# A change to a kernel

A Trainium2 kernel in Tile. Each change is traced through the code before it is run; then its result is given, and at the end why.

## The inputs

From the reference program:

~~~python
D_MODEL = 2048
BATCH = 1
SEQ = 256
DEPTH = 1
CHUNK = 64
EPS = 1e-6
A_HEAD_DIM = 64
A_WIDTH = D_MODEL // 2
A_HEADS = A_WIDTH // A_HEAD_DIM
A_LEFT_CHUNKS = 8
A_BAND = (A_LEFT_CHUNKS + 1) * CHUNK
MAX_REL = 128
N_REL = 2 * MAX_REL + 1
B_WIDTH = D_MODEL - A_WIDTH
B_GROUPS = 8
B_GROUP_DIM = B_WIDTH // B_GROUPS
B_BLOCK = 128
IN_WIDTH = 3 * A_WIDTH + 2 * B_WIDTH
D_FF = 5504
N_MOD = 9
kernel_name = "hybrid_chunk_attn_gmlp_macaron_block"
_first_inputs = setup_inputs
_narrow_inputs = setup_inputs
~~~

The reference program's inputs, by name, type and shape:

~~~text
x: float32 [1, 256, 2048]
c: float32 [1, 2048]
w_ada: float32 [1, 2048, 18432]
b_ada: float32 [1, 18432]
ffn1_pre_g: float32 [1, 2048]
ffn1_post_g: float32 [1, 2048]
ffn1_w_gu: float32 [1, 2048, 11008]
ffn1_w_down: float32 [1, 5504, 2048]
mix_pre_g: float32 [1, 2048]
mix_post_g: float32 [1, 2048]
w_in: float32 [1, 2048, 5120]
rel_bias: float32 [1, 16, 257]
ln_v_g: float32 [1, 1024]
ln_v_b: float32 [1, 1024]
w_s: float32 [1, 8, 128, 128]
b_s: float32 [1, 8, 128]
g_out_a: float32 [1, 1024]
g_out_b: float32 [1, 1024]
w_out: float32 [1, 2048, 2048]
ffn2_pre_g: float32 [1, 2048]
ffn2_post_g: float32 [1, 2048]
ffn2_w_gu: float32 [1, 2048, 11008]
ffn2_w_down: float32 [1, 5504, 2048]
~~~

## The kernel

This version passes the check below. Parts that the changes do not touch are left out, as marked.

~~~python
import math
from contextlib import ExitStack
import numpy as np
import concourse.bass as bass
import concourse.tile as tile
from concourse import mybir
from concourse.masks import make_identity
from concourse._compat import with_exitstack
F32 = mybir.dt.float32
F32R = mybir.dt.float32r
AF = mybir.ActivationFunctionType
ALU = mybir.AluOpType
AX = mybir.AxisListType
P = 128
D = 2048
KT = D // P
S = 256
NT = S // P
FF = 5504
AW = 1024
# ... lines 21 to 23 left out
CH = 512
CHUNKS = [(c, min(CH, FF - c)) for c in range(0, FF, CH)]
# ... lines 26 to 30 left out
V_GA, V_GB, V_BS = 96, 104, 112
V_N = 120
SH, SC, GT = (0, 3, 6), (1, 4, 7), (2, 5, 8)
@with_exitstack
def block_kernel(ctx: ExitStack, tc: tile.TileContext, a: dict, out: bass.AP):
    nc = tc.nc
    PSUM = bass.MemoryType.PSUM
    const = ctx.enter_context(tc.tile_pool(name="const", bufs=1))
    yp = ctx.enter_context(tc.tile_pool(name="yp", bufs=1))
    hp = ctx.enter_context(tc.tile_pool(name="hp", bufs=1))
    wraw = ctx.enter_context(tc.tile_pool(name="wraw", bufs=3))
    wsp = ctx.enter_context(tc.tile_pool(name="wsp", bufs=4))
    adap = ctx.enter_context(tc.tile_pool(name="adap", bufs=2))
    sm = ctx.enter_context(tc.tile_pool(name="sm", bufs=4))
    pmm = ctx.enter_context(tc.tile_pool(name="pmm", bufs=6, space=PSUM))
    ptr = ctx.enter_context(tc.tile_pool(name="ptr", bufs=2, space=PSUM))
    uid = [0]
    def nm(s):
        uid[0] += 1
        return f"{s}_{uid[0]}"
    dr = ctx.enter_context(tc.tile_pool(name="dr", bufs=1, space=bass.MemoryType.DRAM))
    x_dram = dr.tile([S, D], F32, tag="x1", name="x1")
    xs = ExitStack()
    xp = xs.enter_context(tc.tile_pool(name="xp1", bufs=1))
    def load_x(xp, src):
        res = [xp.tile([P, D], F32, tag=f"x{t}", name=nm(f"x{t}")) for t in range(NT)]
        for t in range(NT):
# ... lines 58 to 78 stand in the diff
        nc.tensor.matmul(ps, ah, wl, start=False, stop=False)
        nc.tensor.matmul(ps, al, wh, start=False, stop=stop)
    def load(src, off, n):
# ... lines 82 to 91 stand in the diff
    def rstd(ssq, n, width):
        tot = ssq
        if n > 1:
            tot = sm.tile([P, 1], F32, tag="tot", name=nm("tot"))
            nc.vector.tensor_reduce(tot, ssq, axis=AX.X, op=ALU.add)
        ms = sm.tile([P, 1], F32, tag="ms", name=nm("ms"))
        nc.vector.tensor_scalar(ms, tot, 1.0 / width, EPS, op0=ALU.mult, op1=ALU.add)
        r = sm.tile([P, 1], F32, tag="r", name=nm("r"), bufs=8)
        nc.gpsimd.tensor_tensor(r, ms, mhalf, op=ALU.pow)
        return r
    ada_queue = []
    def ada_block(m, kt):
        st = adap.tile([P, D], F32, tag="ada", name=nm("ada"))
        i = m * KT + kt
        nc.sync.dma_start(st, a["w_ada"][i * P:(i + 1) * P, :])
        nc.vector.tensor_tensor_reduce(
            out=st, in0=st, in1=c_bc, scale=1.0, scalar=bada[:, i:i + 1],
            op0=ALU.mult, op1=ALU.add, accum_out=mod[:, i:i + 1],
        )
    def gain(i, k0, k1):
        nc.vector.scalar_tensor_tensor(
            out=gmul[:, i * KT + k0:i * KT + k1], in0=mod[:, SC[i] * KT + k0:SC[i] * KT + k1],
            scalar=1.0, in1=vec[:, V_PRE[i] + k0:V_PRE[i] + k1], op0=ALU.add, op1=ALU.mult,
        )
    tick_acc = [0.0, 0.0]
    def tick():
        tick_acc[0] += tick_acc[1]
        while tick_acc[0] >= 1.0:
            tick_acc[0] -= 1.0
            if ada_queue:
                ada_block(*ada_queue.pop(0))
    def flush_ada():
        while ada_queue:
            ada_block(*ada_queue.pop(0))
    def gate(i, factor, gp):
        col = sm.tile([P, KT], F32, tag="gcol", name=nm("gcol"), bufs=1)
        nc.vector.scalar_tensor_tensor(
# ... lines 129 to 142 stand in the diff
                hp.tile([P, KT, S], F32R, tag="hlo", name=nm("hlo")))
    def split_act(h32, hi, lo):
        nc.scalar.copy(hi, h32)
        nc.vector.tensor_tensor(lo, h32, hi.bitcast(F32), op=ALU.subtract)
    def pre(i, x, t, ssq, h):
        hi, lo = h
        r = rstd(ssq, 4, D)
# ... lines 150 to 156 stand in the diff
            h32 = sm.tile([P, 4, P], F32, tag="h32", name=nm("h32"), bufs=2)
            for q in range(4):
                kt = 4 * j + q
                g1 = gmul[:, i * KT + kt:i * KT + kt + 1]
                s1 = mod[:, SH[i] * KT + kt:SH[i] * KT + kt + 1]
                if q % 2:
                    nc.scalar.activation(h32[:, q, :], ps[:, q, :], AF.Identity, bias=s1, scale=g1)
# ... lines 164 to 216 stand in the diff
                ah = ap_.tile([P, 4, P], F32R, tag=f"ah{t}", name=nm("ah"), bufs=2)
# ... lines 218 to 231 stand in the diff
                    k1 = min(nk, k0 + 2)
                    wh, wl = split(raw[:, k0 * CH:k1 * CH])
# ... lines 234 to 313 stand in the diff
        gain(0, kt, kt + 1)
        h32 = sm.tile([P, S], F32, tag="h32", name=nm("h32"), bufs=2)
# ... lines 316 to 340 stand in the diff
        ps = [[pmm.tile([P, CH], F32, tag="mm", name=nm("pj")) for _ in range(NT)] for _ in range(2)]
        for kt in range(0, KT, 2):
            raw = load(a["w_in"], win_off[0], 2048)
            win_off[0] += P * 2048
            tick()
            for q in range(2):
                wh, wl = split(raw[:, 1024 * q:1024 * (q + 1)])
                for b in range(2):
                    mv = (wh[:, b * CH:(b + 1) * CH], wl[:, b * CH:(b + 1) * CH])
                    for t in range(NT):
                        ts = slice(t * P, (t + 1) * P)
                        mm3(ps[b][t], (h[0][:, kt + q, ts], h[1][:, kt + q, ts]), mv, kt + q == 0, kt + q == KT - 1)
        return ps
    uv = [yp.tile([P, 2, AW], F32, tag=f"y{t}", name=nm("uv")) for t in range(NT)]
    with tc.tile_pool(name="bp", bufs=1) as bp:
        wst = bp.tile([P, GROUPS, P], F32, tag="wst", name="wst")
        nc.sync.dma_start(wst, a["w_s"])
        nc.gpsimd.memset(wst[64:128, :, 0:64], 0.0)
        lng = bp.tile([P, AW], F32, tag="lng", name="lng")
        nc.sync.dma_start(lng, a["ln_v_g"].partition_broadcast(P))
        lnb = bp.tile([P, AW], F32, tag="lnb", name="lnb")
        nc.sync.dma_start(lnb, a["ln_v_b"].partition_broadcast(P))
        ps = in_pair()
        for t in range(NT):
            v = uv[t][:, 1, :]
            for b in range(2):
                nc.scalar.activation(v[:, b * CH:(b + 1) * CH], ps[b][t], AF.Gelu)
            st = sm.tile([P, 2, 6], F32, tag="bst", name=nm("bst"), bufs=2)
            for b in range(2):
                nc.vector.bn_stats(st[:, b, :], v[:, b * CH:(b + 1) * CH])
            mv = sm.tile([P, 2], F32, tag="bmv", name=nm("bmv"), bufs=2)
            nc.vector.bn_aggr(mv, st)
            ve = sm.tile([P, 1], F32, tag="ms", name=nm("ve"))
            nc.vector.tensor_scalar(ve, mv[:, 1:2], EPS, None, op0=ALU.add)
            r = sm.tile([P, 1], F32, tag="r", name=nm("r"), bufs=8)
            nc.gpsimd.tensor_tensor(r, ve, mhalf, op=ALU.pow)
            nc.vector.tensor_scalar(v, v, mv[:, 0:1], r, op0=ALU.subtract, op1=ALU.mult)
            nc.vector.tensor_tensor(v, v, lng, op=ALU.mult)
            nc.vector.tensor_tensor(v, v, lnb, op=ALU.add)
        ps = in_pair()
        bsq = []
        for t in range(NT):
            u, v = uv[t][:, 0, :], uv[t][:, 1, :]
            for b in range(2):
                nc.scalar.activation(u[:, b * CH:(b + 1) * CH], ps[b][t], AF.Gelu)
            for j in range(2):
                zp = ptr.tile([P, 4, P], F32, tag="tr", name=nm("zp"))
                for q in range(4):
                    gi = 4 * j + q
                    nc.tensor.matmul(zp[:, q, :], wst[:, gi, :], v[:, gi * P:(gi + 1) * P], start=True, stop=True)
                for q in range(4):
                    gi = 4 * j + q
                    us = u[:, gi * P:(gi + 1) * P]
                    nc.vector.scalar_tensor_tensor(out=us, in0=zp[:, q, :], scalar=bt[:, gi:gi + 1], in1=us, op0=ALU.add, op1=ALU.mult)
# ... lines 395 to 400 stand in the diff
            nc.gpsimd.memset(kz[i][64:128, :, 0, :].bitcast(F32), 0.0)
            nc.gpsimd.memset(kz[i][0:64, :, 1, :].bitcast(F32), 0.0)
        oa = [at.tile([P, AW], F32, tag=f"oa{t}", name=f"oa{t}") for t in range(NT)]
        def load_bias(h0):
            bias = at.tile([P, 2, S], F32, tag="bias", name=nm("bias"), bufs=2)
            nc.sync.dma_start(bias, a["rel"][:, h0:h0 + 2, :])
            nc.gpsimd.memset(bias[0:64, :, S - 64:S], MASKED)
            return bias
        def qk_rows(ps, which, t, qt):
            row = at.tile([P, CH], F32, tag="row", name=nm("row"), bufs=2)
            ts = slice(t * P, (t + 1) * P)
            if which == 0:
                nc.scalar.mul(row, ps, 1.0 / math.sqrt(HD))
            else:
                nc.scalar.copy(row, ps)
            tp = ptr.tile([P, 4, P], F32, tag="tr", name=nm("qkt"))
            for q in range(4):
                nc.tensor.transpose(tp[:, q, :], row[:, q * P:(q + 1) * P], ident)
            if which == 0:
                nc.scalar.copy(qt[0][:, :, ts], tp)
                nc.vector.tensor_tensor(qt[1][:, :, ts], tp, qt[0][:, :, ts].bitcast(F32), op=ALU.subtract)
            else:
                for j in range(2):
                    ps_ = slice(64 * j, 64 * j + 64)
                    nc.scalar.copy(kz[0][ps_, :, j, ts], tp[ps_])
                    nc.vector.tensor_tensor(kz[1][ps_, :, j, ts], tp[ps_], kz[0][ps_, :, j, ts].bitcast(F32), op=ALU.subtract)
        def attend(gi, qt, vrow):
            for pr in range(4):
                bias = load_bias(gi * 8 + 2 * pr)
                for t in range(NT):
                    nk = P * (t + 1)
                    ts = slice(t * P, (t + 1) * P)
                    sp = pmm.tile([P, 2, S], F32, tag="mm", name=nm("sp"))
                    mm3(sp[:, :, :nk], (qt[0][:, pr, ts], qt[1][:, pr, ts]),
                        (kz[0][:, pr, :, :nk], kz[1][:, pr, :, :nk]), True, True)
                    sb = at.tile([P, 2, S], F32, tag="sb", name=nm("sb"), bufs=3)
                    mx = sm.tile([P, 2], F32, tag="mx", name=nm("mx"))
                    sumx = sm.tile([P, 2], F32, tag="sumx", name=nm("sumx"))
                    for j in range(2):
                        nc.vector.tensor_tensor_reduce(
                            out=sb[:, j, :nk], in0=sp[:, j, :nk], in1=bias[:, j, S - nk:S],
                            scale=-1.0, scalar=HUGE, op0=ALU.add, op1=ALU.min, accum_out=mx[:, j:j + 1],
                        )
                        nc.scalar.activation(sb[:, j, :nk], sb[:, j, :nk], AF.Exp, bias=mx[:, j:j + 1], scale=-1.0,
                                             accum_out=sumx[:, j:j + 1])
                    rs = sm.tile([P, 2], F32, tag="rs", name=nm("rs"))
                    nc.vector.reciprocal(rs, sumx)
                    pt = ptr.tile([P, 4, P], F32, tag="tr", name=nm("pt"))
                    nb = t + 1
                    for j in range(2):
                        for b in range(nb):
                            nc.tensor.transpose(pt[:, j * nb + b, :], sb[:, j, b * P:(b + 1) * P], ident)
                    pts = at.tile([P, 4, P], F32, tag="pts", name=nm("pts"), bufs=2)
                    nc.scalar.copy(pts[:, :2 * nb, :], pt[:, :2 * nb, :])
                    po = ptr.tile([P, 2, HD], F32, tag="tr", name=nm("po"))
                    for j in range(2):
                        hc = (2 * pr + j) * HD
                        for b in range(nb):
                            nc.tensor.matmul(po[:, j, :], pts[:, j * nb + b, :], vrow[b][:, hc:hc + HD],
                                             start=b == 0, stop=b == nb - 1)
                    for j in range(2):
                        hc = gi * CH + (2 * pr + j) * HD
                        nc.vector.tensor_scalar(oa[t][:, hc:hc + HD], po[:, j, :], rs[:, j:j + 1], None, op0=ALU.mult)
        def new_qt():
            return [at.tile([P, 4, S], F32R, tag=f"qt{i}", name=nm("qt")) for i in range(2)]
        def v_rows(ps):
            res = []
            for t in range(NT):
                vr = at.tile([P, CH], F32, tag=f"vr{t}", name=nm("vr"), bufs=2)
                nc.scalar.copy(vr, ps[t])
                res.append(vr)
            return res
# ... lines 473 to 475 left out
            qk_rows(pa[0][t], 0, t, qt)
        for t in range(NT):
            qk_rows(pa[1][t], 1, t, None)
        pb = in_pair()
        vr = [v_rows(pb[i]) for i in range(2)]
        attend(0, qt, vr[0])
        pc = in_pair()
        qt = new_qt()
        for t in range(NT):
            qk_rows(pc[0][t], 0, t, qt)
        for t in range(NT):
            qk_rows(pc[1][t], 1, t, None)
        m = new_h()
        def merge(rows, k0, vcol):
            for t in range(NT):
                ts = slice(t * P, (t + 1) * P)
                for j in range(2):
                    tp = ptr.tile([P, 4, P], F32, tag="tr", name=nm("mt"))
                    for q in range(4):
                        nc.tensor.transpose(tp[:, q, :], rows[t][:, (4 * j + q) * P:(4 * j + q + 1) * P], ident)
                    h32 = sm.tile([P, 4, P], F32, tag="h32", name=nm("h32"), bufs=2)
                    nc.vector.tensor_tensor(h32, tp, vec[:, vcol + 4 * j:vcol + 4 * j + 4].unsqueeze(2).to_broadcast([P, 4, P]), op=ALU.mult)
                    ks = slice(k0 + 4 * j, k0 + 4 * j + 4)
                    split_act(h32, m[0][:, ks, ts], m[1][:, ks, ts])
        merge([uv[t][:, 0, :] for t in range(NT)], 8, V_GB)
        rb = [rstd(bsq[t], 1, AW) for t in range(NT)]
# ... lines 502 to 529 stand in the diff
            for j in range(2):
                junk = sm.tile([P, CH], F32, tag="xn", name=nm("junk"), bufs=2)
                nc.scalar.activation(junk, oa[t][:, j * CH:(j + 1) * CH], AF.Square, accum_out=sq[:, j:j + 1])
# ... lines 533 to 579 stand in the diff
def _down(w):
# ... lines 581 to 587 stand in the diff
    return [np.stack([v[k + q, :, c, :] for q in range(2) for c in pr], axis=1)
            for pr in pairs for k in range(ks[0], ks[1], 2)]
def _cols(v):
    return np.asarray(v).reshape(-1, P).T
def kernel(**inputs):
    import concourse.bacc as _bacc
    import concourse.tile as _tile
    from concourse import mybir as _mybir
    from concourse.bass_utils import run_bass_kernel_spmd as _run
    w = {k: np.asarray(v) for k, v in inputs.items()}
    dist = np.clip(P + np.arange(P)[:, None] - np.arange(S)[None, :], -MAX_REL, MAX_REL) + MAX_REL
    arrays = {
        "x": w["x"][0],
        "c": w["c"][0],
        "w_ada": w["w_ada"][0].T,
        "b_ada": _cols(w["b_ada"][0]),
# ... lines 604 to 610 stand in the diff
        "ln_v_g": w["ln_v_g"][0],
# ... lines 612 to 618 stand in the diff
    feeds, args = {}, {}
    for name, v in arrays.items():
        v = np.ascontiguousarray(v)
        feeds[f"in_{name}_dram"] = v
        args[name] = nc.dram_tensor(f"in_{name}_dram", v.shape, _mybir.dt.from_np(v.dtype), kind="ExternalInput").ap()
    out = nc.dram_tensor("out_0_dram", (S, D), _mybir.dt.float32, kind="ExternalOutput").ap()
    with _tile.TileContext(nc) as tc:
        block_kernel(tc, args, out)
    r = _run(nc, [feeds], core_ids=[0])
    return r.results[0]["out_0_dram"].reshape(1, S, D)
~~~

## The check

Each version is built for the chip and then run in the instruction-level simulator with its race detector on. The run must end, and the outputs must be finite and agree with the reference within bounds. A version can fail by a data race, a semaphore race, a deadlock, NaN or inf, wrong values, a read of memory that it has not written, or a refusal by the build. The simulator fills memory that was never written with NaN and refuses most reads of bytes that still belong to an earlier tile. Tile gives a tile its slot at its first write; tiles of one tag take their slots in the order in which the code first writes them, while other ready work may be reordered; a deadlock over slots is found when the kernel is built. The race detector takes semaphore waits and drains, with what follows from them, as order. Queue order serves between TensorE's matmuls and transposes, except in the row-tile case below; on another engine it does not order a compute instruction's write after an earlier compute instruction's read, whatever the distance. It also counts as data races, when nothing orders them, two engines on one PSUM bank and 32-partition quadrant, reads included; two matmuls from different row tiles of one tiling mode into one bank and quadrant; and two Pool instructions in which different Q7 cores both read or both write the same 16 partitions, the cores being counted from each operand's start partition. A wait on an engine's compute instruction covers its earlier compute instructions. Most reads of SBUF or PSUM bytes last written under another tensor's name are refused, padding included.

## Change 1, to the kernel above

~~~diff
--- before.py
+++ after.py
@@ -58,21 +58,25 @@
             nc.sync.dma_start(res[t], src[t * P:(t + 1) * P, :])
         return res
     x = load_x(xp, a["x"])
+    c_row = yp.tile([P, D], F32, tag="y1", name="c_row")
+    nc.sync.dma_start(c_row[0:1, :], a["c"].unsqueeze(0))
     c_bc = const.tile([P, D], F32, tag="c_bc", name="c_bc")
-    nc.sync.dma_start(c_bc, a["c"].partition_broadcast(P))
     vec = const.tile([P, V_N], F32, tag="vec", name="vec")
     nc.sync.dma_start(vec, a["vec"])
     bada = const.tile([P, 9 * KT], F32, tag="bada", name="bada")
     nc.sync.dma_start(bada, a["b_ada"])
     ident = const.tile([P, P], F32, tag="ident", name="ident")
     make_identity(nc, ident)
-    ones = const.tile([P, P], F32, tag="ones", name="ones")
+    ones = sm.tile([KT, P], F32, tag="xn", name="ones", bufs=2)
     nc.gpsimd.memset(ones, 1.0)
     mhalf = const.tile([P, 1], F32, tag="mhalf", name="mhalf")
     nc.gpsimd.memset(mhalf, -0.5)
     mod = const.tile([P, 9 * KT], F32, tag="mod", name="mod")
     gmul = const.tile([P, 3 * KT], F32, tag="gmul", name="gmul")
-    nc.scalar.activation(c_bc, c_bc, AF.Silu)
+    for j in range(4):
+        ps = pmm.tile([P, CH], F32, tag="mm", name=nm("cps"))
+        nc.tensor.matmul(ps, ones[0:1, :], c_row[0:1, j * CH:(j + 1) * CH], start=True, stop=True)
+        nc.scalar.activation(c_bc[:, j * CH:(j + 1) * CH], ps, AF.Silu)
     def mm3(ps, st, mv, start, stop):
         (ah, al), (wh, wl) = st, mv
         nc.tensor.matmul(ps, ah, wh, start=start, stop=False)
@@ -82,10 +86,18 @@
         raw = wraw.tile([P, 2048], F32, tag="raw", name=nm("raw"))
         nc.sync.dma_start(raw[:, :n], src[off:off + P * n].rearrange("(p n) -> p n", p=P))
         return raw
+    slots = {"n": 0, "extra": None}
+    def slot(dt=F32R):
+        pool = wsp
+        if slots["extra"] is not None:
+            if slots["n"] % 7 >= 4:
+                pool = slots["extra"]
+            slots["n"] += 1
+        return (pool.tile([P, 1024], dt, tag="hi", name=nm("hi")),
+                pool.tile([P, 1024], dt, tag="lo", name=nm("lo")))
     def split(raw):
         n = raw.shape[1]
-        hi = wsp.tile([P, 1024], F32R, tag="hi", name=nm("hi"))
-        lo = wsp.tile([P, 1024], F32R, tag="lo", name=nm("lo"))
+        hi, lo = slot()
         nc.scalar.copy(hi[:, :n], raw)
         nc.vector.tensor_tensor(lo[:, :n], raw, hi[:, :n].bitcast(F32), op=ALU.subtract)
         return hi, lo
@@ -129,14 +141,14 @@
             out=col, in0=mod[:, GT[i] * KT:(GT[i] + 1) * KT], scalar=factor,
             in1=vec[:, V_POST[i]:V_POST[i] + KT], op0=ALU.mult, op1=ALU.mult,
         )
+        ps = ptr.tile([KT, P], F32, tag="tr", name=nm("gps"))
+        nc.tensor.transpose(ps, col, ident)
+        row = sm.tile([KT, P], F32, tag="xn", name=nm("grow"), bufs=2)
+        nc.scalar.copy(row, ps)
+        gd = dr.tile([KT, P], F32, tag=f"gd{i}", name=nm("gd"))
+        nc.sync.dma_start(gd, row)
         g = gp.tile([P, D], F32, tag="gate", name=nm("gate"))
-        for j in range(4):
-            dg = sm.tile([P, 4, P], F32, tag="dg", name=nm("dg"), bufs=1)
-            for q in range(4):
-                nc.vector.tensor_scalar(dg[:, q, :], ident, col[:, 4 * j + q:4 * j + q + 1], None, op0=ALU.mult)
-            ps = ptr.tile([P, CH], F32, tag="tr", name=nm("gps"))
-            nc.tensor.matmul(ps, ones, dg.rearrange("p q n -> p (q n)"), start=True, stop=True)
-            nc.scalar.copy(g[:, j * CH:(j + 1) * CH], ps)
+        nc.sync.dma_start(g, gd[:, :].rearrange("k p -> (k p)").partition_broadcast(P))
         return g
     def new_h():
         return (hp.tile([P, KT, S], F32R, tag="hhi", name=nm("hhi")),
@@ -150,7 +162,7 @@
         ts = slice(t * P, (t + 1) * P)
         for j in range(4):
             xn = sm.tile([P, CH], F32, tag="xn", name=nm("xn"), bufs=2)
-            nc.scalar.mul(xn, x[t][:, j * CH:(j + 1) * CH], r)
+            nc.vector.tensor_scalar(xn, x[t][:, j * CH:(j + 1) * CH], r, None, op0=ALU.mult)
             ps = ptr.tile([P, 4, P], F32, tag="tr", name=nm("xtp"))
             for q in range(4):
                 nc.tensor.transpose(ps[:, q, :], xn[:, q * P:(q + 1) * P], ident)
@@ -164,53 +176,79 @@
                 else:
                     nc.vector.tensor_scalar(h32[:, q, :], ps[:, q, :], g1, s1, op0=ALU.mult, op1=ALU.add)
             split_act(h32, hi[:, 4 * j:4 * j + 4, ts], lo[:, 4 * j:4 * j + 4, ts])
-    def post(x, t, y, ysq, g):
-        r = rstd(ysq, 4, D)
+    def y_done(t, n, y, ysq, g):
+        ns = slice(n * CH, (n + 1) * CH)
+        junk = sm.tile([P, CH], F32, tag="xn", name=nm("junk"), bufs=2)
+        nc.scalar.activation(junk, y[t][:, ns], AF.Square, accum_out=ysq[t][:, n:n + 1])
+        nc.vector.tensor_tensor(y[t][:, ns], y[t][:, ns], g[:, ns], op=ALU.mult)
+    def new_ysq():
+        return [sm.tile([P, 4], F32, tag="ysq", name=nm("ysq"), bufs=2) for _ in range(NT)]
+    def post(x, t, y, ysq):
+        r = rstd(ysq[t], 4, D)
         xsq = sm.tile([P, 4], F32, tag="xsq", name=nm("xsq"), bufs=2)
         for j in range(4):
             js = slice(j * CH, (j + 1) * CH)
-            nc.vector.scalar_tensor_tensor(out=y[:, js], in0=y[:, js], scalar=r, in1=g[:, js], op0=ALU.mult, op1=ALU.mult)
-            nc.vector.tensor_tensor(x[t][:, js], x[t][:, js], y[:, js], op=ALU.add)
-            nc.scalar.activation(y[:, js], x[t][:, js], AF.Square, accum_out=xsq[:, j:j + 1])
+            nc.vector.scalar_tensor_tensor(out=x[t][:, js], in0=y[t][:, js], scalar=r, in1=x[t][:, js], op0=ALU.mult, op1=ALU.add)
+            junk = sm.tile([P, CH], F32, tag="xn", name=nm("junk"), bufs=2)
+            nc.scalar.activation(junk, x[t][:, js], AF.Square, accum_out=xsq[:, j:j + 1])
         return xsq
-    def ffn(i, wgu, wdn, h, first, ap_):
+    def ffn(wgu, wdn, h, ap_, plan, rate, gate_of, finish):
         hi, lo = h
-        y = [yp.tile([P, D], F32, tag=f"y{t}", name=nm(f"y{t}")) for t in range(NT)] if not first else None
-        off = [0, 0]
-        state = {}
+        ps_of, acc, act_of, stat = {}, {}, {}, {}
         def hst(kt, t):
             return hi[:, kt, t * P:(t + 1) * P], lo[:, kt, t * P:(t + 1) * P]
-        def start(c):
-            w = CHUNKS[c][1]
-            state[c] = [[pmm.tile([P, CH], F32, tag="mm", name=nm("gu")) for _ in range(NT)] for _ in range(2)]
-        def steps(c, k0, k1):
-            w = CHUNKS[c][1]
-            for kt in range(k0, k1, 2):
-                raw = load(wgu, off[0], 4 * w)
-                off[0] += P * 4 * w
-                tick()
-                for q in range(2):
-                    wh, wl = split(raw[:, 2 * q * w:2 * (q + 1) * w])
-                    for b in range(2):
-                        mv = (wh[:, b * w:(b + 1) * w], wl[:, b * w:(b + 1) * w])
-                        for t in range(NT):
-                            mm3(state[c][b][t][:, :w], hst(kt + q, t), mv, kt + q == 0, kt + q == KT - 1)
+        def banks(n_tr=0):
+            res = [pmm.tile([P, CH], F32, tag="mm", name=nm("gu")) for _ in range(4 - n_tr)]
+            res += [ptr.tile([P, CH], F32, tag="tr", name=nm("gu")) for _ in range(n_tr)]
+            return [[res[2 * b + t] for t in range(NT)] for b in range(2)]
+        def visit(c, p, start, stop, bank_outer=False):
+            off, w = CHUNKS[c]
+            raw = load(wgu, 2 * D * off + p * P * 4 * w, 4 * w)
+            tick()
+            sp = [split(raw[:, 2 * q * w:2 * (q + 1) * w]) for q in range(2)]
+            todo = [(q, b, t) for q in range(2) for b in range(2) for t in range(NT)]
+            if bank_outer:
+                todo.sort(key=lambda v: (v[1], v[2], v[0]))
+            for q, b, t in todo:
+                mv = (sp[q][0][:, b * w:(b + 1) * w], sp[q][1][:, b * w:(b + 1) * w])
+                mm3(ps_of[c][b][t][:, :w], hst(2 * p + q, t), mv, start and q == 0, stop and q == 1)
+        def spill(c):
+            if c not in acc:
+                if c == plan[-1][0]:
+                    tl = yp.tile([P, D], F32, tag="y0", name=nm("acc"))
+                    acc[c] = [[tl[:, (2 * b + t) * CH:(2 * b + t + 1) * CH] for t in range(NT)] for b in range(2)]
+                else:
+                    pr = (slots["hold"].tile([P, 1024], F32, tag="hi", name=nm("acc")),
+                          slots["hold"].tile([P, 1024], F32, tag="lo", name=nm("acc")))
+                    acc[c] = [[pr[b][:, t * CH:(t + 1) * CH] for t in range(NT)] for b in range(2)]
+                for b in range(2):
+                    for t in range(NT):
+                        nc.scalar.copy(acc[c][b][t], ps_of[c][b][t])
+            else:
+                for b in range(2):
+                    for t in range(NT):
+                        nc.vector.tensor_tensor(acc[c][b][t], acc[c][b][t], ps_of[c][b][t], op=ALU.add)
+            del ps_of[c]
         def act(c):
             w = CHUNKS[c][1]
             res = []
             for t in range(NT):
-                g_ps, u_ps = state[c][0][t], state[c][1][t]
-                av = ap_.tile([P, CH], F32, tag="av", name=nm("av"), bufs=4)
-                nc.scalar.activation(av[:, :w], g_ps[:, :w], AF.Silu)
-                nc.vector.tensor_tensor(av[:, :w], av[:, :w], u_ps[:, :w], op=ALU.mult)
+                gu = [ps_of[c][b][t][:, :w] for b in range(2)]
+                if c in acc:
+                    for b in range(2):
+                        nc.vector.tensor_tensor(acc[c][b][t], acc[c][b][t], gu[b], op=ALU.add)
+                    gu = [acc[c][b][t] for b in range(2)]
+                av = ap_.tile([P, CH], F32, tag="av", name=nm("av"), bufs=2)
+                nc.scalar.activation(av[:, :w], gu[0], AF.Silu)
+                nc.vector.tensor_tensor(av[:, :w], av[:, :w], gu[1], op=ALU.mult)
                 res.append(av)
-            state[c] = res
+            act_of[c] = res
+            del ps_of[c]
         def trans(c):
-            w = CHUNKS[c][1]
-            nk = w // P
-            res = []
+            nk = CHUNKS[c][1] // P
+            stat[c] = []
             for t in range(NT):
-                av = state[c][t]
+                av = act_of[c][t]
                 ps = ptr.tile([P, 4, P], F32, tag="tr", name=nm("atp"))
                 for q in range(nk):
                     nc.tensor.transpose(ps[:, q, :], av[:, q * P:(q + 1) * P], ident)
@@ -218,14 +256,16 @@
                 al = ap_.tile([P, 4, P], F32R, tag=f"al{t}", name=nm("al"), bufs=2)
                 nc.scalar.copy(ah[:, :nk, :], ps[:, :nk, :])
                 nc.vector.tensor_tensor(al[:, :nk, :], ps[:, :nk, :], ah[:, :nk, :].bitcast(F32), op=ALU.subtract)
-                res.append((ah, al))
-            state[c] = res
-        def down(c, y, last=False):
-            nk = CHUNKS[c][1] // P
-            ysq = [sm.tile([P, 4], F32, tag="ysq", name=nm("ysq"), bufs=2) for _ in range(NT)] if last else None
+                stat[c].append((ah, al))
+        y = []
+        def down(c):
+            off, w = CHUNKS[c]
+            nk = w // P
+            fresh = not y
+            if fresh:
+                y.extend(yp.tile([P, D], F32, tag=f"y{t}", name=nm(f"y{t}")) for t in range(NT))
             for n in range(4):
-                raw = load(wdn, off[1], nk * CH)
-                off[1] += P * nk * CH
+                raw = load(wdn, D * off + n * P * nk * CH, nk * CH)
                 tick()
                 ps = [pmm.tile([P, CH], F32, tag="mm", name=nm("dn")) for _ in range(NT)]
                 for k0 in range(0, nk, 2):
@@ -234,80 +274,124 @@
                     for t in range(NT):
                         for k in range(k0, k1):
                             s = slice((k - k0) * CH, (k - k0 + 1) * CH)
-                            st = (state[c][t][0][:, k, :], state[c][t][1][:, k, :])
+                            st = (stat[c][t][0][:, k, :], stat[c][t][1][:, k, :])
                             mm3(ps[t], st, (wh[:, s], wl[:, s]), k == 0, k == nk - 1)
                 ns = slice(n * CH, (n + 1) * CH)
                 for t in range(NT):
-                    if c == 0:
+                    if fresh:
                         nc.scalar.copy(y[t][:, ns], ps[t])
                     else:
                         nc.vector.tensor_tensor(y[t][:, ns], y[t][:, ns], ps[t], op=ALU.add)
-                    if last:
-                        junk = sm.tile([P, CH], F32, tag="xn", name=nm("junk"), bufs=2)
-                        nc.scalar.activation(junk, y[t][:, ns], AF.Square, accum_out=ysq[t][:, n:n + 1])
-            return ysq
+        def down_last(c, g):
+            off, w = CHUNKS[c]
+            nk = w // P
+            ysq = new_ysq()
+            blocks = []
+            for i in range(nk):
+                raw = load(wdn, D * off + i * P * 2048, 2048)
+                tick()
+                for q in range(2):
+                    wh, wl = split(raw[:, q * 1024:(q + 1) * 1024])
+                    blocks += [(wh[:, :CH], wl[:, :CH]), (wh[:, CH:], wl[:, CH:])]
+            def mm(t, n):
+                ps = pmm.tile([P, CH], F32, tag="mm", name=nm("dn"))
+                for k in range(nk):
+                    mm3(ps, (stat[c][t][0][:, k, :], stat[c][t][1][:, k, :]), blocks[n * nk + k], k == 0, k == nk - 1)
+                return ps
+            def evac(t, n, ps):
+                ns = slice(n * CH, (n + 1) * CH)
+                nc.vector.tensor_tensor(y[t][:, ns], y[t][:, ns], ps, op=ALU.add)
+                y_done(t, n, y, ysq, g)
+            for n in range(4):
+                evac(0, n, mm(0, n))
+            late = [mm(1, n) for n in range(4)]
+            finish(0, y, ysq)
+            for n in range(4):
+                evac(1, n, late[n])
+            finish(1, y, ysq)
         C = len(CHUNKS)
-        if first:
-            for k in range(KT):
-                first(k)
-                if k == 0:
-                    banks = [pmm.tile([P, CH], F32, tag="mm", name=nm("gu0")) for _ in range(6)]
-                    banks += [ptr.tile([P, CH], F32, tag="tr", name=nm("gu0")) for _ in range(2)]
-                    for c in range(2):
-                        state[c] = [[banks[4 * c + 2 * b + t] for t in range(NT)] for b in range(2)]
-                raw = load(wgu, off[0], 4 * CH)
-                off[0] += P * 4 * CH
-                for c in range(2):
-                    wh, wl = split(raw[:, c * 1024:(c + 1) * 1024])
-                    for b in range(2):
-                        mv = (wh[:, b * CH:(b + 1) * CH], wl[:, b * CH:(b + 1) * CH])
-                        for t in range(NT):
-                            mm3(state[c][b][t], hst(k, t), mv, k == 0, k == KT - 1)
-            y = [yp.tile([P, D], F32, tag=f"y{t}", name=nm(f"y{t}")) for t in range(NT)]
-            act(1)
-            act(0)
-            start(2)
-            steps(2, 0, 4)
-            trans(0)
-            steps(2, 4, 8)
-            trans(1)
-            down(0, y)
-            steps(2, 8, KT)
-            act(2)
-            down(1, y)
-            nxt = 3
+        todo, ready = [], []
+        if plan:
+            kts, credit = 0, 0.0
+            held = plan[0][0]
+            for v, (c, p) in enumerate(plan):
+                while kts < 2 * p + 2:
+                    first(kts)
+                    kts += 1
+                fresh = c not in ps_of
+                if fresh:
+                    for o in [o for o in ps_of if o != held]:
+                        spill(o)
+                    ps_of[c] = banks(0 if c == held else 2)
+                rest = plan[v + 1:]
+                nxt = [d for d, _ in rest if d != held]
+                stop = c not in [d for d, _ in rest] or (c != held and nxt and nxt[0] != c)
+                visit(c, p, fresh, bool(stop), bank_outer=True)
+                credit += 0.4
+                while credit >= 1.0:
+                    credit -= 1.0
+                    if kts < KT:
+                        first(kts)
+                        kts += 1
+                if p == KT // 2 - 1:
+                    if ready:
+                        trans(ready[-1])
+                    act(c)
+                    ready.append(c)
+            for o in list(ps_of):
+                spill(o)
+            todo = [c for c in sorted(acc, reverse=True) if c not in ready]
+            started = todo + ready
+            todo += [c for c in range(C) if c not in started]
         else:
-            start(0)
-            steps(0, 0, KT)
-            act(0)
-            nxt = 1
-        for c in range(nxt, C):
-            start(c)
-            steps(c, 0, KT // 2)
-            trans(c - 1)
-            steps(c, KT // 2, KT)
+            todo = list(range(C))
+        tick_acc[1] = rate
+        for c in todo:
+            if plan and c not in acc and slots["extra"] is None:
+                slots["extra"] = slots["hold"]
+            p0 = max(p for d, p in plan if d == c) + 1 if c in acc else 0
+            pm, pe = (p0 + KT // 2) // 2, KT // 2
+            ps_of[c] = banks()
+            for p in range(p0, pe):
+                if p == pm:
+                    for r in ready:
+                        if r not in stat:
+                            trans(r)
+                visit(c, p, p == p0, p == pe - 1)
             act(c)
-            if c < C - 1:
-                down(c - 1, y)
-        down(C - 2, y)
-        trans(C - 1)
-        return y, down(C - 1, y, last=True)
+            if c == todo[-1]:
+                g = gate_of()
+            for r in ready:
+                down(r)
+            ready = [c]
+        trans(ready[0])
+        down_last(ready[0], g)
     h = new_h()
-    gs = ExitStack()
-    gp = gs.enter_context(tc.tile_pool(name="gp0", bufs=1))
-    xnT = [yp.tile([P, 8, S], F32, tag=f"y{t}", name=nm("xnT")) for t in range(2)]
+    pts = []
     for t in range(NT):
-        xsq = sm.tile([P, 1], F32, tag="xsq0", name=nm("xsq0"), bufs=2)
-        junk = gp.tile([P, D], F32, tag="gate", name=nm("junk"))
-        nc.scalar.activation(junk, x[t], AF.Square, accum_out=xsq)
-        r = rstd(xsq, 1, D)
+        xsq = sm.tile([P, 4], F32, tag="xsq", name=nm("xsq0"), bufs=2)
+        for j in range(4):
+            junk = sm.tile([P, CH], F32, tag="h32", name=nm("junk"), bufs=2)
+            nc.scalar.activation(junk, x[t][:, j * CH:(j + 1) * CH], AF.Square, accum_out=xsq[:, j:j + 1])
+        r = rstd(xsq, 4, D)
         for j in range(4):
             xn = sm.tile([P, CH], F32, tag="xn", name=nm("xn"), bufs=2)
-            nc.scalar.mul(xn, x[t][:, j * CH:(j + 1) * CH], r)
-            ps = ptr.tile([P, 4, P], F32, tag="tr", name=nm("xtp"))
+            nc.vector.tensor_scalar(xn, x[t][:, j * CH:(j + 1) * CH], r, None, op0=ALU.mult)
+            if len(pts) < 6:
+                ps = pmm.tile([P, 4, P], F32, tag="mm", name=nm("xtp"))
+            else:
+                ps = ptr.tile([P, 4, P], F32, tag="tr", name=nm("xtp"))
             for q in range(4):
                 nc.tensor.transpose(ps[:, q, :], xn[:, q * P:(q + 1) * P], ident)
-            nc.scalar.copy(xnT[j // 2][:, 4 * (j % 2):4 * (j % 2) + 4, t * P:(t + 1) * P], ps)
+            pts.append(ps)
+    xnT = [xp.tile([P, 8, S], F32, tag=f"x{i}", name=nm("xnT")) for i in range(2)]
+    for j in range(4):
+        for t in range(NT):
+            dst = xnT[j // 2][:, 4 * (j % 2):4 * (j % 2) + 4, t * P:(t + 1) * P]
+            if t:
+                nc.scalar.copy(dst, pts[4 * t + j])
+            else:
+                nc.vector.tensor_copy(dst, pts[4 * t + j])
     def first(kt):
         ada_block(SC[0], kt)
         ada_block(SH[0], kt)
@@ -316,25 +400,29 @@
         nc.scalar.activation(h32, xnT[kt // 8][:, kt % 8, :], AF.Identity,
                              bias=mod[:, SH[0] * KT + kt:SH[0] * KT + kt + 1], scale=gmul[:, kt:kt + 1])
         split_act(h32, h[0][:, kt, :], h[1][:, kt, :])
-    gs.close()
-    ada_queue += [(GT[0], k) for k in range(KT)]
-    ada_queue += [(m, k) for m in (SC[1], SH[1], SC[2]) for k in range(KT)]
-    tick_acc[1] = 64 / (10 * 12)
-    with tc.tile_pool(name="ap1", bufs=2) as ap_:
-        y, ysq = ffn(0, a["w_gu1"], a["w_dn1"], h, first, ap_)
-    flush_ada()
-    gain(1, 0, KT)
-    gain(2, 0, KT)
-    h = new_h()
-    with tc.tile_pool(name="gp1", bufs=1) as gp:
-        g = gate(0, 0.5, gp)
-        for t in range(NT):
-            xsq = post(x, t, y[t], ysq[t], g)
-            pre(1, x, t, xsq, h)
-            nc.sync.dma_start(x_dram[t * P:(t + 1) * P, :], x[t])
-    xs.close()
-    ada_queue += [(m, k) for m in (GT[1], SH[2]) for k in range(KT)]
-    tick_acc[1] = 0.7
+    PLAN = ([(0, 0), (1, 0), (2, 0), (3, 0), (4, 0)]
+            + [(4, 1), (0, 1), (3, 1), (2, 1), (1, 1)]
+            + [(1, 2), (0, 2), (0, 3), (1, 3), (2, 2), (2, 3), (3, 2), (3, 3), (4, 2), (4, 3)]
+            + [(4, 4), (0, 4), (4, 5), (0, 5), (4, 6), (0, 6), (4, 7), (0, 7)])
+    wx = ExitStack()
+    slots["hold"] = wx.enter_context(tc.tile_pool(name="wx1", bufs=3))
+    h2, x1 = [], []
+    with tc.tile_pool(name="ap1", bufs=2) as ap_, tc.tile_pool(name="gp1", bufs=1) as gp:
+        def gate1():
+            flush_ada()
+            gain(1, 0, KT)
+            x1.extend(load_x(xp, a["x"]))
+            return gate(0, 0.5, gp)
+        def finish1(t, y, ysq):
+            if not h2:
+                h2.extend(new_h())
+            pre(1, x1, t, post(x1, t, y, ysq), h2)
+            nc.sync.dma_start(x_dram[t * P:(t + 1) * P, :], x1[t])
+        ada_queue += [(m, k) for m in (GT[0], SC[1], SH[1]) for k in range(KT)]
+        ffn(a["w_gu1"], a["w_dn1"], h, ap_, PLAN, 0.6, gate1, finish1)
+    h = h2
+    ada_queue += [(m, k) for m in (SC[2], SH[2], GT[1]) for k in range(KT)]
+    tick_acc[1] = 1.0
     bt = vec[:, V_BS:V_BS + GROUPS]
     win_off = [0]
     def in_pair():
@@ -395,6 +483,9 @@
             sq = sm.tile([P, 1], F32, tag="bsq", name=nm("bsq"), bufs=2)
             nc.scalar.activation(v, u, AF.Square, accum_out=sq)
             bsq.append(sq)
+    slots["extra"] = None
+    wx.close()
+    xs.close()
     with tc.tile_pool(name="at", bufs=1) as at:
         kz = [at.tile([P, 4, 2, S], F32R, tag=f"kz{i}", name=f"kz{i}") for i in range(2)]
         for i in range(2):
@@ -502,28 +593,33 @@
         attend(1, qt, vr[1])
         wo_off = [0]
         y = [uv[t].rearrange("p a b -> p (a b)") for t in range(NT)]
-        def out_pair(half, evac):
+        def wo_visit(kt, k0, n_mm):
+            raw = load(a["w_out"], wo_off[0], 2048)
+            wo_off[0] += P * 2048
+            tick()
+            return [split(raw[:, 1024 * q:1024 * (q + 1)]) for q in range(2)]
+        def wo_mm(ps, sp, k0, kt, t):
+            for b in range(2):
+                mv = (sp[0][:, b * CH:(b + 1) * CH], sp[1][:, b * CH:(b + 1) * CH])
+                ts = slice(t * P, (t + 1) * P)
+                mm3(ps[b][t], (m[0][:, k0 + kt, ts], m[1][:, k0 + kt, ts]), mv, kt == 0, kt == 7)
+        def wo_banks():
+            return [[pmm.tile([P, CH], F32, tag="mm", name=nm("wo")) for _ in range(NT)] for _ in range(2)]
+        def out_pair(half, n2):
             k0 = 8 if half == 0 else 0
-            for n2 in range(2):
-                ps = [[pmm.tile([P, CH], F32, tag="mm", name=nm("wo")) for _ in range(NT)] for _ in range(2)]
-                for kt in range(0, 8, 2):
-                    raw = load(a["w_out"], wo_off[0], 2048)
-                    wo_off[0] += P * 2048
-                    tick()
-                    for q in range(2):
-                        wh, wl = split(raw[:, 1024 * q:1024 * (q + 1)])
-                        for b in range(2):
-                            mv = (wh[:, b * CH:(b + 1) * CH], wl[:, b * CH:(b + 1) * CH])
-                            for t in range(NT):
-                                ts = slice(t * P, (t + 1) * P)
-                                kk = k0 + kt + q
-                                mm3(ps[b][t], (m[0][:, kk, ts], m[1][:, kk, ts]), mv, kt + q == 0, kt + q == 7)
-                for t in range(NT):
-                    for b in range(2):
-                        evac(t, 2 * n2 + b, ps[b][t])
-        def evac_b(t, n, ps):
-            nc.scalar.mul(y[t][:, n * CH:(n + 1) * CH], ps, rb[t])
-        out_pair(0, evac_b)
+            ps = wo_banks()
+            for kt in range(0, 8, 2):
+                sp = wo_visit(kt, k0, 2)
+                for q in range(2):
+                    for t in range(NT):
+                        wo_mm(ps, sp[q], k0, kt + q, t)
+            return ps
+        for n2 in range(2):
+            ps = out_pair(0, n2)
+            for t in range(NT):
+                for b in range(2):
+                    n = 2 * n2 + b
+                    nc.scalar.mul(y[t][:, n * CH:(n + 1) * CH], ps[b][t], rb[t])
         asq = []
         for t in range(NT):
             sq = sm.tile([P, 2], F32, tag="asq", name=nm("asq"), bufs=2)
@@ -533,47 +629,57 @@
             asq.append(sq)
         ra = [rstd(asq[t], 2, AW) for t in range(NT)]
         merge(oa, 0, V_GA)
-        ysq = [sm.tile([P, 4], F32, tag="ysq", name=nm("ysq"), bufs=2) for _ in range(NT)]
+    xp = ctx.enter_context(tc.tile_pool(name="xp2", bufs=1))
+    wx2 = ctx.enter_context(tc.tile_pool(name="wx2", bufs=3))
+    x2, h3 = [], []
+    with tc.tile_pool(name="gp2", bufs=1) as gp:
+        ysq = new_ysq()
         def evac_a(t, n, ps):
             ns = slice(n * CH, (n + 1) * CH)
             nc.vector.scalar_tensor_tensor(out=y[t][:, ns], in0=ps, scalar=ra[t], in1=y[t][:, ns], op0=ALU.mult, op1=ALU.add)
-            junk = sm.tile([P, CH], F32, tag="xn", name=nm("junk"), bufs=2)
-            nc.scalar.activation(junk, y[t][:, ns], AF.Square, accum_out=ysq[t][:, n:n + 1])
-        out_pair(1, evac_a)
-    flush_ada()
-    h = new_h()
-    xp = ctx.enter_context(tc.tile_pool(name="xp2", bufs=1))
-    x = load_x(xp, x_dram)
-    with tc.tile_pool(name="gp2", bufs=1) as gp:
+            y_done(t, n, y, ysq, g)
+        flush_ada()
+        gain(2, 0, KT)
         g = gate(1, 1.0, gp)
-        for t in range(NT):
-            xsq = post(x, t, y[t], ysq[t], g)
-            pre(2, x, t, xsq, h)
+        ps = out_pair(1, 0)
+        slots["extra"], slots["n"] = wx2, 0
+        x2.extend(load_x(xp, x_dram))
+        for t in range(NT):
+            for b in range(2):
+                evac_a(t, b, ps[b][t])
+        LAG = 6
+        ps = wo_banks()
+        sp = []
+        for kt in range(8 + LAG):
+            if kt < 8 and kt % 2 == 0:
+                sp += wo_visit(kt, 0, 2)
+            if kt < 8:
+                wo_mm(ps, sp[kt], 0, kt, 0)
+            if kt >= LAG:
+                wo_mm(ps, sp[kt - LAG], 0, kt - LAG, 1)
+        h3.extend(new_h())
+        for t in range(NT):
+            for b in range(2):
+                evac_a(t, 2 + b, ps[b][t])
+            pre(2, x2, t, post(x2, t, y, ysq), h3)
     ada_queue += [(GT[2], k) for k in range(KT)]
-    tick_acc[1] = 0.2
-    with tc.tile_pool(name="ap2", bufs=2) as ap_:
-        y, ysq = ffn(2, a["w_gu2"], a["w_dn2"], h, None, ap_)
-    flush_ada()
-    gp = ctx.enter_context(tc.tile_pool(name="gp3", bufs=1))
-    g = gate(2, 0.5, gp)
-    for t in range(NT):
-        r = rstd(ysq[t], 4, D)
-        for j in range(4):
-            js = slice(j * CH, (j + 1) * CH)
-            nc.vector.scalar_tensor_tensor(out=y[t][:, js], in0=y[t][:, js], scalar=r, in1=g[:, js], op0=ALU.mult, op1=ALU.mult)
-            nc.vector.tensor_tensor(x[t][:, js], x[t][:, js], y[t][:, js], op=ALU.add)
-            nc.sync.dma_start(out[t * P:(t + 1) * P, js], x[t][:, js])
+    with tc.tile_pool(name="ap2", bufs=2) as ap_, tc.tile_pool(name="gp3", bufs=1) as gp:
+        def gate3():
+            flush_ada()
+            return gate(2, 0.5, gp)
+        def finish3(t, y, ysq):
+            r = rstd(ysq[t], 4, D)
+            for j in range(4):
+                js = slice(j * CH, (j + 1) * CH)
+                nc.vector.scalar_tensor_tensor(out=x2[t][:, js], in0=y[t][:, js], scalar=r, in1=x2[t][:, js], op0=ALU.mult, op1=ALU.add)
+                nc.sync.dma_start(out[t * P:(t + 1) * P, js], x2[t][:, js])
+        ffn(a["w_gu2"], a["w_dn2"], h3, ap_, None, 0.15, gate3, finish3)
 def _flat(units):
     return np.concatenate([np.ascontiguousarray(u).reshape(-1) for u in units])
-def _gu(w, paired):
+def _gu(w):
     g, u = w[:, :FF].reshape(KT, P, FF), w[:, FF:].reshape(KT, P, FF)
     units = []
-    rest = CHUNKS
-    if paired:
-        for k in range(KT):
-            units.append(np.stack([g[k, :, 0:CH], u[k, :, 0:CH], g[k, :, CH:2 * CH], u[k, :, CH:2 * CH]], axis=1))
-        rest = CHUNKS[2:]
-    for c, n in rest:
+    for c, n in CHUNKS:
         for k in range(0, KT, 2):
             units.append(np.stack([v[k + q, :, c:c + n] for q in range(2) for v in (g, u)], axis=1))
     return _flat(units)
@@ -581,7 +687,10 @@
     units = []
     for c, n in CHUNKS:
         blk = w[c:c + n].reshape(n // P, P, 4, CH)
-        units += [blk[:, :, j, :].transpose(1, 0, 2) for j in range(4)]
+        if c != CHUNKS[-1][0]:
+            units += [blk[:, :, j, :].transpose(1, 0, 2) for j in range(4)]
+    seq = [blk[k, :, j, :] for j in range(4) for k in range(n // P)]
+    units += [np.stack(seq[i:i + 4], axis=1) for i in range(0, len(seq), 4)]
     return _flat(units)
 def _pairs(w, ks, pairs):
     v = w.reshape(-1, P, w.shape[1] // CH, CH)
@@ -604,7 +713,7 @@
         "vec": np.concatenate([_cols(w[k][0]) for k in (
             "ffn1_pre_g", "mix_pre_g", "ffn2_pre_g", "ffn1_post_g", "mix_post_g", "ffn2_post_g",
             "g_out_a", "g_out_b", "b_s")], axis=1),
-        "w_gu1": _gu(w["ffn1_w_gu"][0], True),
+        "w_gu1": _gu(w["ffn1_w_gu"][0]),
         "w_dn1": _down(w["ffn1_w_down"][0]),
         "w_in": _flat(_pairs(w["w_in"][0], (0, KT), ((8, 9), (6, 7), (0, 2), (4, 5), (1, 3)))),
         "rel": w["rel_bias"][0][:, dist].transpose(1, 0, 2),
@@ -612,7 +721,7 @@
         "ln_v_b": w["ln_v_b"][0],
         "w_s": w["w_s"][0].transpose(2, 0, 1),
         "w_out": _flat(_pairs(w["w_out"][0], (8, 16), ((0, 1), (2, 3))) + _pairs(w["w_out"][0], (0, 8), ((0, 1), (2, 3)))),
-        "w_gu2": _gu(w["ffn2_w_gu"][0], False),
+        "w_gu2": _gu(w["ffn2_w_gu"][0]),
         "w_dn2": _down(w["ffn2_w_down"][0]),
     }
     nc = _bacc.Bacc("TRN2", target_bir_lowering=False, num_devices=1)
~~~

### Trace

1. Hunks in order.
 - c load: `c_row` (yp tag y1, row 0), `ones` moved to sm tag xn as [16,128], four K=1 matmuls into pmm, Silu into `c_bc`.
 - `slot`: chooses wsp (4 slots) or `slots["extra"]` for hi/lo.
 - `gate`: transpose in ptr, row in sm xn, DRAM tile `gd{i}`, broadcast load into `g`.
 - `pre`: one multiply moves from ScalarE to VectorE.
 - `y_done`, `new_ysq`, `post`: the gate is multiplied in early; junk goes to xn.
 - `ffn`: visits, `spill` into accumulators, `plan`; banks from pmm (6) and ptr (2); `down_last`.
 - First norm: pmm/ptr transposes, xnT in xp tags x0/x1.
 - `PLAN`, pool wx1 with bufs=3, `gate1`, `finish1`.
 - Pools wx and xs closed before `at`.
 - Output projection: `wo_visit`, LAG=6, pools xp2, wx2, gp2.
 - Second FFN with plan None; host packing `_gu`, `_down`.

2. c load. Is anything unwritten read? `c_row[0:1, :]` is written by DMA, and the matmul reads `c_row[0:1, j*CH:(j+1)*CH]`, row 0 only. `ones[0:1, :]` lies inside the memset. The operands are K=1, M=128, N=512, one 2 KiB bank. All `c_bc` columns are written before `ada_block` reads them. Closed.

3. `gate`. `col` is [128,16], so its transpose is [16,128]. `row` is written whole, then DMA to `gd`, then a broadcast read of `(k p)`, giving feature k*128+p. DRAM tile `gd` is written before it is read, and Tile tracks that dependence. The Trainium skill says that DMAs on one queue are not ordered without a semaphore wait; the tracked read-after-write supplies the wait. Closed.

4. `post`. y·g is formed in `y_done` after the square is taken, then x + r·(y·g). The statistic uses ungated y, as before. Closed.

5. SBUF space during the first FFN, in bytes per partition, small tiles padded to 32.
 - const: 8192+480+576+512+32+576+192 = 10560.
 - yp 16384, hp 32768, wraw 24576, wsp 32768, adap 16384.
 - sm: xn 4096, h32 4096, small tags about 1408, so 9600.
 - xp1 16384, wx1 24576, ap1 (av 4096 + ah/al 16384) 20480, gp1 8192.
 - Sum 212672. The Trainium skill gives 224 KiB less 16 KiB of scratch, about 208 KiB. It fits by about 160 bytes on the printed tiles. Phase `at`: 143040 + 59392 = 202432, also inside.

6. Plan loop, first trips. `held = plan[0][0]` is 0.
 - (0,0): fresh, `banks(0)` takes four pmm slots, kept until chunk 0 is acted on.
 - (1,0): fresh, nothing to spill, `banks(2)` takes the other two pmm slots and both ptr slots.
 - (2,0): spills 1. The test `c == plan[-1][0]` compares 1 with the last plan entry. PLAN ends in `(4, 7), (0, 7)`, so `plan[-1][0]` is 0. The else branch runs: wx1 hi/lo, first pair.
 - (3,0): spills 2, second pair. (4,0): spills 3, third pair.
 - (4,1): 4 is still in `ps_of`. (0,1): held.
 - (3,1): not in `ps_of`, so `spill(4)` runs first. 4 is not in `acc`.

7. Which tile does `acc[4]` get? 4 == 0 is false, so again `slots["hold"].tile(..., tag="hi")`, a fourth pair. The pool is `tc.tile_pool(name="wx1", bufs=3)`, three slots per tag. Chunk 0, the only one the test would send to y0, is never spilled: the loop spills only `o != held`, and `act(0)` deletes `ps_of[0]` at (0,7). So y0 stays unused here while four accumulators contend for three slots.

8. Could an earlier pair be free by then? The last readers of `acc[1]`, `acc[2]` and `acc[3]` are the adds, the Silu and the multiply in `act(c)`. These chunks reach only p=3 in PLAN, so their `act` comes in the later loop over `todo = [3, 2, 1]`. No release lies before `act(3)`.

9. Could the scheduler run `act(3)` ahead of the copies into `acc[4]`? It needs new banks for chunk 3, first the ones at (3,1), then the ones at (3,2), then the later `banks()` call. Of the six pmm slots, chunk 0 holds four and chunk 4's first visit holds two; chunk 4 also holds both ptr slots. Chunk 4's banks are released only after `nc.scalar.copy(acc[c][b][t], ps_of[c][b][t])` in `spill(4)`. Chunk 0's are released after `act(0)` at the plan's end, and its (0,2) visit and later ones need nothing from `acc`.

10. Can chunk 0 finish on its own and free its four pmm slots for chunk 3? pmm tiles are first written in code order, so the next pmm tiles are those of (3,1). If chunk 0 ran ahead, freed pmm slots could serve (3,1)'s two pmm tiles, but its two ptr tiles still need the ptr slots that chunk 4 holds until `spill(4)`. Chunk 3's (3,1) accumulation into those ptr banks therefore cannot start, so its spill add into `acc[3]` cannot complete and `act(3)`, which follows it, cannot run. The same blocks 2 and 1, whose visits come later in the same tags.

11. The cycle: the copy into `acc[4]` waits for a wx1 slot; every wx1 slot waits for `act(3)`, `act(2)` or `act(1)`; each of those waits for ptr banks; the ptr banks wait for the copy out of chunk 4. Nothing outside the cycle breaks it: `slots["extra"]` is still None, so no `split` uses wx1, and the pool has no other user. The cycle exists on every schedule.

12. Remaining places, briefly. `down_last`: the last chunk has 384 columns, nk=3, 12 blocks in six hi/lo pairs, within 4+3 slots. LAG loop: at kt=6 pairs 6 and 7 are made; pair 7 needs the slot of pair 0, whose last matmul (t=1, kt=6) does not need pair 7. Closed. Host `_gu` offset `2*D*off + p*P*4*w` matches 2·2048·n elements per chunk; `_down` packs the last chunk as three [128,4,512] units, matching `i*P*2048`. Pools: `wx.close()` precedes `xs.close()`, the reverse of opening. Closed.

13. Weighing. Space is tight but holds, and data flow and packing close. The one fault is the fourth accumulator pair asked of a three-slot pool, since the y0 test names chunk 0 where chunk 4 is the fourth chunk spilled. The forecast is a slot deadlock, found while the kernel is built, before any value is computed.

Verdict before the run: it deadlocks (chance of passing: 4 in 100).

### Result

The version deadlocked.

~~~text
DeadlockException: Deadlock detected!
Tile acc_116_549 (needed by I-551, InstTensorCopy from kernel.py::226) is waiting for a slot of tag 'hi' of pool 'wx1' (bufs=3); all of that tag's slots are held by acc_67_327, acc_81_382, acc_92_426.
Tile acc_117_550 (needed by I-553, InstTensorCopy from kernel.py::226) is waiting for a slot of tag 'lo' of pool 'wx1' (bufs=3); all of that tag's slots are held by acc_68_328, acc_82_383, acc_93_427.
Tile gu_118_555 (needed by I-569, InstMatmult from kernel.py::82) is waiting for a slot of tag 'mm' of pool 'pmm' (bufs=6); all of that tag's slots are held by gu_49_251, gu_50_252, gu_51_253, gu_52_254, gu_94_432, gu_95_433.
Tile gu_120_557 (needed by I-581, InstMatmult from kernel.py::82) is waiting for a slot of tag 'tr' of pool 'ptr' (bufs=2); all of that tag's slots are held by gu_96_434, gu_97_435.
Tile hi_144_656 (needed by I-658, InstTensorCopy from kernel.py::101) is waiting for a slot of tag 'hi' of pool 'wsp' (bufs=4); all of that tag's slots are held by hi_123_561, hi_125_565, hi_135_614, hi_137_618.
Tile raw_167_789 (needed by I-790, InstDMACopy from kernel.py::87) is waiting for a slot of tag 'raw' of pool 'wraw' (bufs=3); all of that tag's slots are held by raw_143_654, raw_151_699, raw_156_733.
Tile gcol_1653_8335 (needed by I-8336, InstTensorScalarPtr from kernel.py::140) is waiting for a slot of tag 'gcol' of pool 'sm' (bufs=1); all of that tag's slots are held by gcol_1005_5302.
If the tiles on a line above must be live at the same time, raise bufs= for their tag or give some of them another tag.
  line 734, in kernel: with _tile.TileContext(nc) as tc:
~~~

## Trying a fix

Steps 6 to 11 found this fault. In the message, acc_116_549 and acc_117_550 are the fourth hi/lo pair, for chunk 4, asked of wx1 with bufs=3; gu_120_557 waits on ptr slots held by gu_96_434 and gu_97_435. A repair can send the fourth accumulator to the idle y0.

~~~diff
--- before.py
+++ after.py
@@ -215,5 +215,5 @@
         def spill(c):
             if c not in acc:
-                if c == plan[-1][0]:
+                if len(acc) == 3:
                     tl = yp.tile([P, D], F32, tag="y0", name=nm("acc"))
                     acc[c] = [[tl[:, (2 * b + t) * CH:(2 * b + t + 1) * CH] for t in range(NT)] for b in range(2)]
~~~

Chunks 1, 2 and 3 take the three wx1 pairs; chunk 4 finds three entries in acc and takes y0, which holds its four 512-column parts exactly. The copies then free chunk 4's ptr and pmm banks. act(4) reads y0 before the first down asks for y0 and y1, so no new slot cycle should form. No space is added, but all code after the plan is still unproven by a run. Chance of passing: 82 in 100.

The patched version passed the check.

The run confirms that the build no longer deadlocks and that the patched version passes the check; it was not run on a chip. The patch cures the fault and gives up nothing of the change. `len(acc) == 3` leans on `bufs=3` and on the order of `PLAN`. Raising wx1 to four slots would add 8192 bytes, more than step 5 leaves.

## Why change 1 failed

The deciding rule, that a tile waits for a slot of its tag until one is released, comes from the message; no order of the ready work helps when every release lies behind the waiting write. Before the change nothing was spilled: chunks 0 and 1 kept their eight PSUM banks through all of `for k in range(KT):`, and each later chunk ran to its end in its own four banks, so no accumulator needed a slot.

On a chip. The build stops while the instructions are being ordered, so no program exists and nothing reaches a chip.

The trace in hindsight. The forecast was right, by the real cause: steps 6 and 7 found the test and the fourth pair, and step 11 closed the cycle. Step 5 holds: its terms add up to 212672, which is just under the limit of about 208 KiB, and the patched version, which leaves the pools as they are, was built. Step 8 holds too: with the plan run to its end chunk 4 would be in `acc` as well, but it reaches p=7 at `(4, 7)` and is then in `ready`, so `todo` begins with [3, 2, 1]; the step leaves out only that the loop continues with 5 to 10.

To carry over. When accumulators are shared between a pool of fixed `bufs` and one special tile chosen by a test, list which chunks are really spilled and live together, and check that the test picks one of them, so that no more than `bufs` of them are left to the pool at once.
